# A change to a kernel

A Trainium2 kernel in raw Bass. Each change is traced through the code before it is run; then its result is given, and at the end why.

## The inputs

From the reference program:

~~~python
D_MODEL = 2048
BATCH = 1
SEQ = 512
DEPTH = 1
DEC_BATCH = 8
DEC_SEQ = 4
PAST_LEN = 4096
PAGE_SIZE = 128
N_MEM = 256
POOL_WIDTH = D_MODEL // 2
CONV_WIDTH = D_MODEL - POOL_WIDTH
POOL_WINDOWS = (2, 4, 8, 16)
N_POOL_GROUPS = len(POOL_WINDOWS)
POOL_GC = POOL_WIDTH // N_POOL_GROUPS
POOL_BUF = max(POOL_WINDOWS) - 1
CONV_K = 3
CONV_BUF = CONV_K - 1
N_CONV_HEADS = 8
IN_COLS = POOL_WIDTH + 3 * CONV_WIDTH
N_XHEADS = 4
XHEAD_DIM = D_MODEL // N_XHEADS
D_FF = 4 * D_MODEL
EPS = 1e-6
kernel_name = "hymba_pool_conv_memxattn_step"
_drawn_inputs = setup_inputs
def setup_inputs(seed: int = 0) -> dict:
    key = jax.random.key(seed)
    ks = jax.random.split(key, 24)
    f = jnp.float32
    n = lambda k, shape, s: jax.random.normal(k, shape, f) * s
    return {
        "x_prompt": n(ks[0], (BATCH, SEQ, D_MODEL), 1.0),
        "x_sample": n(ks[1], (DEC_BATCH, DEC_SEQ, D_MODEL), 1.0),
        "mem_prompt": n(ks[2], (BATCH, N_MEM, D_MODEL), 1.0),
        "cache_mem_k": n(ks[3], (DEPTH, DEC_BATCH, N_MEM, N_XHEADS, XHEAD_DIM), 1.0),
        "cache_mem_v": n(ks[4], (DEPTH, DEC_BATCH, N_MEM, N_XHEADS, XHEAD_DIM), 1.0),
        "state_pool": n(ks[5], (DEPTH, DEC_BATCH, POOL_BUF, POOL_WIDTH), 1.0),
        "state_conv": n(ks[6], (DEPTH, DEC_BATCH, CONV_BUF, CONV_WIDTH), 1.0),
        "norm_mix": 1.0 + n(ks[7], (DEPTH, D_MODEL), 0.05),
        "w_in": n(ks[8], (DEPTH, D_MODEL, IN_COLS), D_MODEL ** -0.5),
        "w_pool": n(ks[9], (DEPTH, N_POOL_GROUPS, POOL_GC, POOL_GC), POOL_GC ** -0.5),
        "pool_scale": 1.0 + n(ks[10], (DEPTH, POOL_WIDTH), 0.05),
        "conv_w": n(ks[11], (DEPTH, CONV_K, CONV_WIDTH), CONV_K ** -0.5),
        "w_out": n(ks[12], (DEPTH, D_MODEL, D_MODEL), D_MODEL ** -0.5),
        "norm_attn": 1.0 + n(ks[13], (DEPTH, D_MODEL), 0.05),
        "norm_mem": 1.0 + n(ks[14], (DEPTH, D_MODEL), 0.05),
        "w_q": n(ks[15], (DEPTH, D_MODEL, D_MODEL), D_MODEL ** -0.5),
        "w_k": n(ks[16], (DEPTH, D_MODEL, D_MODEL), D_MODEL ** -0.5),
        "w_v": n(ks[17], (DEPTH, D_MODEL, D_MODEL), D_MODEL ** -0.5),
        "w_o": n(ks[18], (DEPTH, D_MODEL, D_MODEL), D_MODEL ** -0.5),
        "norm_mlp": 1.0 + n(ks[19], (DEPTH, D_MODEL), 0.05),
        "w_up": n(ks[20], (DEPTH, D_MODEL, D_FF), D_MODEL ** -0.5),
        "w_down": n(ks[21], (DEPTH, D_FF, D_MODEL), D_FF ** -0.5),
        "norm_final": 1.0 + n(ks[22], (D_MODEL,), 0.05),
    }
def setup_inputs(seed=0):
    import zlib
    import numpy as np
    out = dict(_drawn_inputs(seed))
    spreads = {}
    factors = {'norm_attn': 8.0}
    for name, (base, spread) in spreads.items():
        noise = np.random.default_rng([zlib.crc32(name.encode()), seed]).standard_normal(out[name].shape)
        drawn = base * np.exp(spread * noise) if base else spread * noise
        out[name] = __import__('jax').numpy.asarray(drawn.astype(out[name].dtype))
    for name, factor in factors.items():
        out[name] = (out[name] * factor).astype(out[name].dtype)
    return out
~~~

## The kernel

This version passes the check below. Parts that the changes do not touch are left out, as marked.

~~~python
import concourse.bass as bass
from concourse import mybir
from contextlib import ExitStack, contextmanager
F32 = mybir.dt.float32
F32R = mybir.dt.float32r
ACT = mybir.ActivationFunctionType
ALU = mybir.AluOpType
AX = mybir.AxisListType
ds = bass.ds
P = 128
D = 2048
KT = D // P
SEQ, NB, DEC = 512, 8, 4
SAMPLE = NB * DEC
TOK = SEQ + SAMPLE
HALF = TOK // 2
CH = 8
MEM = 256
HEADS, HT = 4, 4
HD = HT * P
# ... lines 21 to 23 left out
POOL_LINE = PAD + SEQ + NB * (PAD + DEC)
# ... lines 25 to 32 left out
G_MIX, G_ATTN, G_MEM, G_MLP, G_FINAL = (KT * n for n in range(5))
POOL_SCALE = 5 * KT
CONV_W = POOL_SCALE + CH
ONES = CONV_W + 3 * CH
IDENT = ONES + P
INV = IDENT + P
# ... lines 39 to 45 stand in the diff
    ("pool_map", 2,  8,  8, 0,  0,  0,  0),
    ("pool_out", 16, 16, 0, 0,  0,  0,  0),
    ("conv_in", 48, 24,  8, 8,  8,  0,  0),
    ("conv_out", 16, 16, 16, 0, 0, 16, 16),
    ("q_proj",  32, 16,  0, 0,  0,  0,  0),
    ("attend_0", 0,  0, 10, 0,  8,  0,  0),
# ... lines 52 to 61 left out
def starts():
    at, out = dict.fromkeys(COUNTS, 0), {}
    for name, *adds in PHASES:
        out[name] = dict(at)
        for key, add in zip(COUNTS, adds):
            at[key] += add
# ... lines 68 to 72 left out
TURNS = 12
# ... lines 74 to 77 left out
class Steps:
    def __init__(self, eng, sem):
        self.eng, self.sem, self.base, self.n = eng, sem, 0, 0
    def did(self, ins):
        ins.then_inc(self.sem, 1)
# ... lines 83 to 85 left out
    def then(self, ins):
        self.did(ins)
        self.settle()
    @contextmanager
    def loop(self, first, last, each):
        before = self.base + self.n
        with self.eng.Fori(first, last) as i:
# ... lines 93 to 96 left out
def build(nc, weights, x_t, mem_t, params, cache_k, cache_v, pool_state, conv_state,
          y_t, k_t, v_out, pool_new, conv_new):
    ctx = ExitStack()
    with ctx:
# ... lines 101 to 106 left out
        a_at = room(KT * 2 * TOK * 4)
        b_at = room(CH * 2 * TOK * 4)
        A = at("inner_a", [P, KT, 2, TOK], F32R, a_at)
        B = at("inner_b", [P, CH, 2, TOK], F32R, b_at)
        MEMS = at("mem_split", [P, KT, 2, MEM], F32R, b_at)
        Q = at("queries", [P, KT, TOK], F32, b_at)
        a_half = a_at + CH * 2 * TOK * 4
        MEM_RAW = at("mem_raw", [P, KT, MEM], F32, a_half)
        Y = at("y_out", [P, KT, TOK], F32, a_at)
        X = at("residual", [P, KT, TOK], F32, room(KT * TOK * 4))
# ... lines 117 to 119 left out
        PAR = at("par", [P, PARAMS], F32, room(PARAMS * 4))
        RSTD = at("rstd", [P, TOK], F32, room(TOK * 4))
        SUMS = at("square_sums", [P, TOK], F32, room(TOK * 4))
        RSTDM = at("rstd_mem", [P, MEM + 2], F32, room((MEM + 2) * 4))
        t_at = room(5 * POOL_LINE * 4)
        TA, TB, TC, TD, TE = (at(f"temp_{n}", [P, POOL_LINE], F32, t_at + n * POOL_LINE * 4) for n in range(5))
# ... lines 126 to 133 left out
        KV = at("kv_heads", [P, 2, UNIT], F32, a_half)
        CACHE_A = at("cache_ring_a", [P, 2, GROUPS, 512], F32, a_half + 8192)
        PT = at("probs_turned", [P, 2, SEQ], F32, a_half + 24576)
        PS = at("sample_probs_turned", [P, 2, 2, P], F32, a_half + 28672)
        OS = at("sample_out", [P, 2, HD], F32, a_half + 30720)
        CACHE_T = at("cache_ring_t", [P, 2, GROUPS, 512], F32, t_at)
        PROBS = at("probs", [P, 12, MEM], F32, t_at)
        KEYS = at("keys_even", [P, UNIT], F32, t_at + 12288)
        assert cnew_at - t_at >= 16384 and CH * 2 * TOK * 4 >= 34816
        M = ctx.enter_context(nc.psum_tensor("psum_main", [P, 4, 512], F32))
        S = ctx.enter_context(nc.psum_tensor("psum_side", [P, 4, 512], F32))
        def sem(name):
            return ctx.enter_context(nc.semaphore(name))
# ... lines 147 to 149 left out
        units_used = sem("units_used")
# ... lines 151 to 156 left out
        squared = sem("squared")
        summed = sem("summed")
        sums_done = sem("sums_done")
        warm = sem("warm")
        var_ready = sem("var_ready")
        root_ready = sem("root_ready")
        y_ready = sem("y_ready")
# ... lines 164 to 170 stand in the diff
        pool_loaded = [sem(f"pool_loaded_{n}") for n in range(2)]
        pool_kept = sem("pool_kept")
        pool_stored = [sem(f"pool_stored_{n}") for n in range(2)]
        group_done = sem("group_done")
        conv_loaded = sem("conv_loaded")
# ... lines 176 to 184 left out
        probs_ready = sem("probs_ready")
        turned = sem("turned")
        turned_out = sem("turned_out")
# ... lines 188 to 193 left out
        def pool_map_out(c):
            return (M, S)[c // 2 % 2][:, 2 * (c % 2):2 * (c % 2) + 2, 0:HALF]
        def turned_at(item):
            return item % 2
        def cache_ring(n):
            return (CACHE_T if n < 2 * SETS else CACHE_A)[:, n % 2]
        def unit(name, extra, n):
            u = START[name]["units"] + n
            return extra + u // RING, u % RING
# ... lines 203 to 207 left out
        def _(sp):
# ... lines 209 to 212 left out
            for n, (k0, k1) in enumerate(MEM_PIECES):
                sp.dma_start(MEM_RAW[:, k0:k1, :], mem_v[:, k0:k1, :]).then_inc(mem_loaded[n], 16)
                if n != 1:
                    load(0, max(0, n - 1))
            with sp.Fori(1, UNITS // RING) as turn:
# ... lines 218 to 223 left out
            for t in range(0, KT, 2):
                sp.wait_ge(y_ready, KT + t + 2)
                sp.dma_start(y_t[1, :, t:t + 2, :], Y[:, t:t + 2, HALF:TOK]).then_inc(y_stored[1], 16)
            sp.wait_ge(y_stored[1], 16 * KT // 2)
        @block.gpsimd
# ... lines 229 to 236 stand in the diff
            with pool.Fori(0, KT // 2) as i:
                for j in range(2):
                    pool.wait_ge(psum_free, i * 2 + (j + 1))
                    pool.dma_start(k_t[i * 2 + j], (TC, TD)[j][:, 0:MEM]).then_inc(k_stored[j], 16)
            with pool.Fori(0, D // 512) as i:
                for j in range(2):
                    pool.wait_ge(v_staged, i * 2 + (j + 1))
                    pool.dma_start(v_out[i, j], (TC, TD)[j][:, 0:512]).then_inc(v_stored[j], 16)
            for c in range(CH):
                pool.wait_ge(pool_kept, c + 1)
                pool.dma_start(pool_new[c], PNEW[:, c % 2, :]).then_inc(pool_stored[c % 2], 16)
                if c + 2 < CH:
# ... lines 249 to 251 left out
            for j in range(2):
                pool.wait_ge(k_stored[j], 16 * KT // 2)
# ... lines 254 to 292 left out
            for t in range(0, KT, 4):
# ... lines 294 to 298 left out
            pool.wait_ge(y_stored[0], 16 * KT // 4)
        @block.scalar
        def _(act):
# ... lines 302 to 305 left out
            def convert_next(u):
                act.wait_ge(units_used, count(u))
                convert(later(u, RING))
# ... lines 309 to 311 left out
            def square(k, n, source, width):
                act.wait_ge(summed, n - 1)
                act.activation((TA, TB)[k % 2][:, 0:width], source, ACT.Square).then_inc(squared, 1)
            def round_a(t, gain):
                act.activation(A[:, t, 0, :], X[:, t, :], ACT.Identity, scale=PAR[:, gain + t:gain + t + 1]) \
# ... lines 317 to 319 left out
            act.wait_ge(par_loaded, 16)
            for n, (k0, k1) in enumerate(MEM_PIECES):
                act.wait_ge(mem_loaded[n], 16)
                for k in range(k0, k1):
                    act.activation(MEMS[:, k, 0, :], MEM_RAW[:, k, :], ACT.Identity,
# ... lines 325 to 346 stand in the diff
            with act.Fori(0, 8) as i:
                for j in range(4):
                    convert_next(unit("v_proj", i, j))
            root(1, RSTD[:, :])
            s0 = START["pool_in"]
            for c in range(CH):
                for n in range(2):
                    convert_next(unit("pool_in", 0, 2 * c + n))
                act.wait_ge(values, s0["values"] + c + 1)
                act.activation(B[:, c, 0, :], TE[:, 0:TOK], ACT.Copy).then_inc(rounded, 1)
            for g in range(4):
                if g % 2 == 0:
                    act.wait_ge(group_done, g // 2 + 1)
                else:
                    act.wait_ge(units_used, START["pool_map"]["units"] + g // 2 + 1)
# ... lines 362 to 365 left out
                if g % 2 == 1:
                    convert_next(unit("pool_map", 0, g // 2))
            def down(name, extra=0, groups=4):
                with act.Fori(0, groups) as i:
                    for j in range(4):
                        convert_next(unit(name, i + extra, j))
            def down_last(name, gain):
                s = START[name]
                for i in range(4):
                    for j in range(4):
                        t = i * 4 + j
                        convert_next(unit(name, i, j))
                        act.wait_ge(psum_free, t + (s["tiles"] + 1))
                        round_a(t, gain)
                        square(j, t + s["squares"], X[:, t, :], TOK)
            down("pool_out")
            s0 = START["conv_in"]
            for i in range(CH // 2):
                for j in range(2):
                    for n in range(6):
                        convert_next(unit("conv_in", i * 3, 6 * j + n))
                    act.wait_ge(values, i * 2 + (s0["values"] + j + 1))
                    act.activation(B[:, i * 2 + j, 0, :], TB[:, 0:TOK], ACT.Copy).then_inc(rounded, 1)
            down_last("conv_out", G_ATTN)
            root(2, RSTD[:, :])
            with act.Fori(0, 8) as i:
                for j in range(4):
                    convert_next(unit("q_proj", i, j))
            def attend(g):
                for j in range(2):
                    act.wait_ge(negmax_ready, 10 * g + j + 1)
                    for r in range(2):
                        e = 2 * j + r
                        act.activation(PROBS[:, e, :], S[:, 2 + j, r * MEM:r * MEM + MEM], ACT.Exp,
                                       bias=NEGMAX[:, e:e + 1], scale=SCALE,
                                       accum_out=ROWSUM[:, e:e + 1]).then_inc(exps, 1)
                for p in range(8):
                    act.wait_ge(negmax_ready, 10 * g + p + 3)
                    act.activation(PROBS[:, 4 + p, :], M[:, p % 4, 0:MEM], ACT.Exp, bias=NEGMAX[:, 4 + p:5 + p],
# ... lines 405 to 409 left out
                def high_samples(j):
                    item = TURNS * g + (6, 11)[j]
                    act.wait_ge(turned, item + 1)
                    act.activation(tiles[:, HT * j:HT * j + HT, 0, SEQ:TOK],
                                   S[:, turned_at(item), 0:P].rearrange("p (c n) -> p c n", c=HT),
# ... lines 415 to 427 left out
            def up(c):
                s = START["up_0"]
                for i in range(4):
                    for j in range(2):
                        for n in range(2):
                            convert_next(unit("up_0", i + c * 8, 2 * j + n))
                        act.wait_ge(values, c * 8 + i * 2 + (s["values"] + j + 1))
                        act.activation(B[:, i * 2 + j, 0, :], TB[:, 0:TOK], ACT.Copy).then_inc(rounded, 1)
            with act.Fori(0, FF_CHUNKS - 1) as c:
# ... lines 437 to 439 left out
            for h in range(2):
                s = START[f"final_{h}"]
                half = slice(h * HALF, h * HALF + HALF)
                for t in range(KT):
                    if h == 0 or t < KT - RING:
                        convert_next(unit(f"final_{h}", 0, t))
                    act.wait_ge(psum_free, s["tiles"] + t + 1)
                    square(t, t + s["squares"], X[:, t, half], HALF)
                    if h == 1 and t == 3:
                        root(4, RSTD[:, 0:HALF])
            root(5, RSTD[:, HALF:TOK])
        @block.vector
        def _(dve):
            steps = Steps(dve, dve_steps)
# ... lines 454 to 458 left out
            def convert_next(u):
                convert(later(u, RING))
            def add_squares(k, n, out, width):
                dve.wait_ge(squared, n + 1)
                dve.wait_ge(summed, n)
                dve.tensor_tensor(out[:, 0:width], out[:, 0:width], (TA, TB)[k % 2][:, 0:width], ALU.add) \
                    .then_inc(summed, 1)
            def rstd(n, source, out, flat):
                dve.wait_ge(sums_done, n + 1)
                dve.tensor_scalar(out, source, 1.0 / D, EPS, ALU.mult, ALU.add).then_inc(var_ready, 1)
                width = flat.shape[1]
                r, y, z = TC[:, 0:width], TD[:, 0:width], TE[:, 0:width]
                dve.wait_ge(root_ready, n + 1)
                steps.then(dve.reciprocal(y, r))
                steps.then(dve.tensor_tensor(z, y, y, ALU.mult))
                steps.then(dve.scalar_tensor_tensor(z, z, -0.5, flat, ALU.mult, ALU.mult))
                steps.then(dve.scalar_tensor_tensor(flat, z, 1.5, y, ALU.add, ALU.mult))
            def rstd_tokens(n, squares):
                dve.wait_ge(summed, squares)
                dve.wait_ge(sums_done, n + 1)
                steps.did(dve.memset(SUMS[:, :], 0.0))
                rstd(n, S[:, 0:2, 0:HALF], halves(RSTD[:, :]), RSTD[:, :])
            def low_a(t, count_rounded, gain):
                dve.wait_ge(rounded, count_rounded)
                dve.scalar_tensor_tensor(A[:, t, 1, :], X[:, t, :], PAR[:, ds(t + gain, 1)],
                                         A[:, t, 0, :].bitcast(F32), ALU.mult, ALU.subtract).then_inc(a_ready, 1)
# ... lines 485 to 491 stand in the diff
                    dve.wait_ge(rounded, k + 1)
                    dve.scalar_tensor_tensor(MEMS[:, k, 1, :], MEM_RAW[:, k, :], PAR[:, G_MEM + k:G_MEM + k + 1],
                                             MEMS[:, k, 0, :].bitcast(F32), ALU.mult, ALU.subtract) \
# ... lines 495 to 513 stand in the diff
                if j >= 2 or not isinstance(i, int) or i:
                    dve.wait_ge(k_stored[j % 2], i * 32 + 16 * (j // 2))
                product(unit("k_proj", i * 2, 2 * j + 1))
                dve.tensor_tensor((TC, TD)[j % 2][:, 0:MEM], M[:, j, 0:MEM], RSTDM[:, 0:MEM], ALU.mult) \
                    .then_inc(psum_free, 1)
                low_a(t, t + (s0["rounded"] + 1), G_MIX)
                add_squares(j, t + s0["squares"], SUMS, TOK)
                if more:
                    for n in (4, 5):
                        convert_next(unit("k_proj", i * 2, 2 * j + n))
            for j in range(4):
                key_tile(0, j)
            with dve.Fori(1, 3) as i:
                for j in range(4):
                    key_tile(i, j)
            for j in range(4):
                key_tile(3, j, j < 2)
            for j in range(2):
                dve.wait_ge(k_stored[j], 16 * KT // 2)
            for i in range(4):
                for n in range(8):
                    if n < 7:
                        convert_next(unit("v_proj", 2 * i, n))
                product(unit("v_proj", 2 * i, 7))
                for j in range(2):
                    if i:
                        dve.wait_ge(v_stored[j], 16 * i)
                    dve.tensor_scalar((TC, TD)[j][:, 0:512], M[:, 2 * (i % 2) + j, 0:512],
                                      RSTDM[:, MEM + j:MEM + j + 1], None, ALU.mult).then_inc(v_staged, 1)
                convert_next(unit("v_proj", 2 * i, 7))
# ... lines 544 to 547 left out
            steps.then(dve.memset(TA[:, :], 0.0))
# ... lines 549 to 551 left out
            for c in range(CH):
                w = WINDOWS[c // 2]
                ps = M[:, 2 * (c % 2):2 * (c % 2) + 2, 0:HALF]
                convert_next(unit("pool_in", 0, 2 * c))
                product(unit("pool_in", 0, 2 * c + 1))
                dve.wait_ge(values, c) if c else None
                steps.did(dve.tensor_tensor(TA[:, PAD:PAD + HALF], ps[:, 0, :], RSTD[:, 0:HALF], ALU.mult))
                steps.did(dve.tensor_tensor(TA[:, PAD + HALF:PAD + SEQ], ps[:, 1, 0:SEQ - HALF],
                                            RSTD[:, HALF:SEQ], ALU.mult))
                dve.tensor_tensor(own(TA)[:, :, PAD:PAD + DEC], by_row(ps[:, 1, SEQ - HALF:HALF]),
                                  by_row(RSTD[:, SEQ:TOK]), ALU.mult).then_inc(psum_free, 1)
                dve.wait_ge(pool_loaded[c % 2], 16 * (c // 2 + 1))
                steps.then(dve.tensor_copy(own(TA)[:, :, 0:PAD], by_row(PSTATE[:, c % 2, :])))
# ... lines 565 to 567 left out
                steps.then(dve.tensor_copy(PNEW[:, c % 2, 0:POOL_KEEP], TA[:, PAD + SEQ - POOL_KEEP:PAD + SEQ]))
                dve.tensor_copy(by_row(PNEW[:, c % 2, POOL_KEEP:]), own(TA)[:, :, PAD + DEC - POOL_KEEP:]) \
                    .then_inc(pool_kept, 1)
                total, spare, shift = TA, [TC, TD], 1
                while shift < w:
                    out, lo = spare[0], 2 * shift - 1
                    steps.then(dve.tensor_tensor(out[:, lo:POOL_LINE], total[:, lo:POOL_LINE],
                                                 total[:, lo - shift:POOL_LINE - shift], ALU.add))
# ... lines 576 to 578 left out
                steps.then(dve.tensor_tensor(TB[:, 0:w - 1], line(total)[:, 0:w - 1], PAR[:, INV:INV + w - 1],
                                             ALU.mult))
                steps.did(dve.tensor_tensor(TE[:, 0:w - 1], TB[:, 0:w - 1], line(TA)[:, 0:w - 1], ALU.subtract))
                steps.then(dve.scalar_tensor_tensor(TE[:, w - 1:SEQ], line(total)[:, w - 1:], 1.0 / w,
                                                    line(TA)[:, w - 1:], ALU.mult, ALU.subtract))
                dve.scalar_tensor_tensor(by_row(TE[:, SEQ:TOK]), own(total)[:, :, PAD:], 1.0 / w,
                                         own(TA)[:, :, PAD:], ALU.mult, ALU.subtract).then_inc(values, 1)
# ... lines 586 to 598 left out
            def add_to_residual(u, t, j):
                product(u)
                dve.tensor_tensor(halves(X[:, t, :]), M[:, 2 * (j % 2):2 * (j % 2) + 2, 0:HALF],
                                  halves(X[:, t, :]), ALU.add).then_inc(psum_free, 1)
# ... lines 603 to 622 left out
            steps.then(dve.memset(TC[:, 0:CPAD], 0.0))
            with steps.loop(0, CH // 2, 16) as i:
                for j in range(2):
                    c = i * 2 + j
                    def evacuate(n, out):
                        convert_next(unit("conv_in", i * 3, 6 * j + 2 * n))
                        product(unit("conv_in", i * 3, 6 * j + 2 * n + 1))
                        m = 2 * ((3 * j + n) % 2)
                        dve.tensor_tensor(halves(out[:, 0:TOK]), M[:, m:m + 2, 0:HALF], halves(RSTD[:, :]),
                                          ALU.mult).then_inc(psum_free, 1)
                        convert_next(unit("conv_in", i * 3, 6 * j + 2 * n + 1))
                    dve.wait_ge(values, c + s0["values"])
                    dve.wait_ge(b_ready, c + s0["b"])
                    evacuate(0, TA)
                    evacuate(1, TB)
                    dve.wait_ge(psum_free, i * 6 + (s0["tiles"] + 3 * j + 2))
                    steps.did(dve.tensor_tensor(TC[:, CPAD:CPAD + SEQ], TA[:, 0:SEQ], TB[:, 0:SEQ], ALU.mult))
                    steps.did(dve.tensor_tensor(own(TC)[:, :, CPAD:], by_row(TA[:, SEQ:TOK]),
                                                by_row(TB[:, SEQ:TOK]), ALU.mult))
                    steps.then(dve.tensor_copy(own(TC)[:, :, 0:CPAD], by_row(CSTATE[:, c, :])))
                    steps.did(dve.tensor_copy(CNEW[:, c, 0:CPAD], TC[:, SEQ:SEQ + CPAD]))
                    tap = lambda n: PAR[:, ds(c + (CONV_W + n * CH), 1)]
                    steps.then(dve.tensor_scalar(line(TD), line(TC, 2), tap(0), None, ALU.mult))
                    steps.then(dve.scalar_tensor_tensor(line(TD), line(TC, 1), tap(1), line(TD), ALU.mult, ALU.add))
                    steps.then(dve.scalar_tensor_tensor(line(TD), line(TC), tap(2), line(TD), ALU.mult, ALU.add))
                    dve.tensor_copy(by_row(CNEW[:, c, CPAD:]), own(TC)[:, :, DEC:]).then_inc(conv_kept, 1)
                    evacuate(2, TE)
                    dve.wait_ge(psum_free, i * 6 + (s0["tiles"] + 3 * j + 3))
                    dve.wait_ge(conv_kept, c + 1)
                    steps.then(dve.tensor_tensor(TB[:, 0:SEQ], TE[:, 0:SEQ], TD[:, CPAD:CPAD + SEQ], ALU.mult))
                    dve.tensor_tensor(by_row(TB[:, SEQ:TOK]), by_row(TE[:, SEQ:TOK]), own(TD)[:, :, CPAD:],
                                      ALU.mult).then_inc(values, 1)
                    dve.wait_ge(rounded, c + (s0["rounded"] + 1))
                    dve.tensor_tensor(B[:, c, 1, :], TB[:, 0:TOK], B[:, c, 0, :].bitcast(F32), ALU.subtract) \
# ... lines 657 to 659 left out
            with dve.Fori(0, KT // 2) as i:
                for j in range(2):
                    convert_next(unit("q_proj", i, 2 * j))
# ... lines 663 to 665 left out
                    convert_next(unit("q_proj", i, 2 * j + 1))
            def attend(g):
                s = START[f"attend_{g}"]
                def negmax(e, n, scores):
                    steps.then(dve.tensor_reduce(ROWMAX[:, e:e + n], scores, AX.X, ALU.max))
                    dve.tensor_scalar(NEGMAX[:, e:e + n], ROWMAX[:, e:e + n], -SCALE, None, ALU.mult) \
                        .then_inc(negmax_ready, 1)
                def sample_max(j):
                    dve.wait_ge(cache_used, key_set(2 * g + j, SETS))
                    negmax(2 * j, 2, S[:, 2 + j, :].rearrange("p (r m) -> p r m", r=2))
                def prompt_max(p):
                    dve.wait_ge(heads_scored, 8 * g + p + 1)
                    negmax(4 + p, 1, M[:, p % 4, 0:MEM])
                def normalise(e):
                    dve.wait_ge(exps, 12 * g + e + 1)
                    steps.then(dve.reciprocal(ROWINV[:, e:e + 1], ROWSUM[:, e:e + 1]))
                    dve.tensor_scalar(PROBS[:, e, :], PROBS[:, e, :], ROWINV[:, e:e + 1], None, ALU.mult) \
                        .then_inc(probs_ready, 1)
                def copy_turned_samples(j):
                    item = TURNS * g + (0, 5)[j]
                    dve.wait_ge(turned, item + 1)
                    if g or j:
# ... lines 688 to 702 stand in the diff
                        dve.wait_ge(turned, TURNS)
                    dve.tensor_copy(OS[:, r, :], S[:, 2 + r, :]).then_inc(os_copied, 1)
                tiles = A if g == 0 else B
                def low_prompt(c):
                    dve.wait_ge(rounded, s["rounded"] + (1, 2, 3, 5, 6, 7, 8, 10)[c])
                    dve.tensor_tensor(tiles[:, c, 1, 0:SEQ], M[:, c % 4, 0:SEQ],
                                      tiles[:, c, 0, 0:SEQ].bitcast(F32), ALU.subtract).then_inc(b_ready, 1)
                def low_samples(j):
                    dve.wait_ge(rounded, s["rounded"] + (4, 9)[j])
                    head = slice(HT * j, HT * j + HT)
                    dve.tensor_tensor(tiles[:, head, 1, SEQ:TOK],
                                      S[:, turned_at(TURNS * g + (6, 11)[j]), 0:P]
                                      .rearrange("p (c n) -> p c n", c=HT),
                                      tiles[:, head, 0, SEQ:TOK].bitcast(F32), ALU.subtract) \
                        .then_inc(turned_out, 1)
                sample_max(0)
                sample_max(1)
                for e in (0, 1):
                    normalise(e)
                for p in range(4):
                    prompt_max(p)
                    normalise(2 + p)
                copy_turned_samples(0)
                prompt_max(4)
                normalise(6)
                prompt_max(5)
                normalise(7)
# ... lines 730 to 739 stand in the diff
                low_prompt(1)
# ... lines 741 to 750 stand in the diff
                low_prompt(7)
            attend(0)
            down("o_proj_0")
            attend(1)
            down_last("o_proj_1", G_MLP)
            rstd_tokens(3, START["up_0"]["squares"])
            s0 = START["up_0"]
            def up(c):
                with dve.Fori(0, 4) as i:
                    for j in range(2):
                        n = c * 8 + i * 2
                        convert_next(unit("up_0", i + c * 8, 2 * j))
                        product(unit("up_0", i + c * 8, 2 * j + 1))
                        dve.wait_ge(values, n + (s0["values"] + j))
                        dve.scalar_tensor_tensor(halves(TA[:, 0:TOK]), M[:, 2 * j:2 * j + 2, 0:HALF], 0.0,
# ... lines 766 to 768 left out
                        dve.tensor_tensor(TB[:, 0:TOK], TA[:, 0:TOK], TA[:, 0:TOK], ALU.mult).then_inc(values, 1)
                        convert_next(unit("up_0", i + c * 8, 2 * j + 1))
                        dve.wait_ge(rounded, n + (s0["rounded"] + j + 1))
                        dve.tensor_tensor(B[:, i * 2 + j, 1, :], TB[:, 0:TOK], B[:, i * 2 + j, 0, :].bitcast(F32),
                                          ALU.subtract).then_inc(b_ready, 1)
            with dve.Fori(0, FF_CHUNKS - 1) as c:
# ... lines 775 to 777 left out
            def final_tile(h, i, j, more=True):
                t, u, half = i * 4 + j, unit(f"final_{h}", i, j), slice(h * HALF, h * HALF + HALF)
                product(u)
                dve.tensor_tensor(X[:, t, half], M[:, j, 0:HALF], X[:, t, half], ALU.add).then_inc(psum_free, 1)
                if more:
                    convert_next(u)
                n = t + START[f"final_{h}"]["squares"]
                dve.wait_ge(squared, n + 1)
                dve.wait_ge(summed, n)
                dve.tensor_tensor(SUMS[:, half], SUMS[:, half], (TA, TB)[j % 2][:, 0:HALF], ALU.add) \
                    .then_inc(summed, 1)
            def final_rstd(h):
                half = slice(h * HALF, h * HALF + HALF)
                rstd(4 + h, S[:, h, 0:HALF], RSTD[:, half], RSTD[:, half])
            def output(h, t):
                half = slice(h * HALF, h * HALF + HALF)
                dve.scalar_tensor_tensor(Y[:, t, half], X[:, t, half], PAR[:, ds(t + G_FINAL, 1)], RSTD[:, half],
                                         ALU.mult, ALU.mult).then_inc(y_ready, 1)
            with dve.Fori(0, 4) as i:
# ... lines 797 to 803 left out
            with dve.Fori(1, 3) as i:
# ... lines 805 to 811 left out
            for t in range(KT):
                output(1, t)
        @block.tensor
        def _(pe):
            ones, ident = PAR[:, ONES:ONES + P], PAR[:, IDENT:IDENT + P]
            def split_products(outs, weights_at, inner, first, last):
                passes = [(WHI, 0), (WHI, 1), (WLO, 0)]
                for n, (w, part) in enumerate(passes):
                    for out, moving in zip(outs, inner(part)):
                        ins = pe.matmul(out, weights_at(w), moving, start=first and n == 0,
                                        stop=last and n == len(passes) - 1)
                return ins
            def multiply(u, m, tiles, k0, first, last, ready=None):
                pe.wait_ge(split_ready, count(u))
                outs = [M[:, 2 * m + h, 0:HALF] for h in range(2)]
                for kk in range(CH):
# ... lines 828 to 830 left out
                    ins = split_products(
# ... lines 832 to 834 left out
                ins.then_inc(units_used, 1)
            def up_tile(name, extra, n, t, ready=None, between=None):
# ... lines 837 to 839 left out
                if between:
                    between()
                multiply(unit(name, extra, n + 1), m, A, CH, False, True, ready)
            def up(name, tiles, extra=0, t0=None, first=0):
                t0 = START[name]["tiles"] if t0 is None else t0
                with pe.Fori(first, tiles // 2) as i:
                    for j in range(2):
                        up_tile(name, i + extra, 2 * j, i * 2 + j + t0)
            def down(name, tiles, ready, extra=0, t0=None, apart=False):
# ... lines 849 to 857 left out
                with pe.Fori(1 if apart else 0, 4) as i:
                    group(i, range(4))
            def sum_squares(n, squares, halves=(0, 1)):
                pe.wait_ge(summed, squares)
                for h in halves:
                    ins = pe.matmul(S[:, h, 0:HALF], ones, SUMS[:, h * HALF:h * HALF + HALF], start=True, stop=True)
                ins.then_inc(sums_done, 1)
# ... lines 865 to 867 left out
            def key_tile(i, j, peeled, between=None):
                if not peeled:
                    pe.wait_ge(psum_free, i * 4 + (j - 3))
                for half in range(2):
                    u = unit("k_proj", i * 2, 2 * j + half)
                    pe.wait_ge(split_ready, count(u))
                    for kk in range(CH):
                        k = CH * half + kk
                        if peeled and j == 0:
                            pe.wait_ge(mem_ready, k + 1)
# ... lines 878 to 894 stand in the diff
            def value_tile(extra, i):
                for n in range(8):
                    u = unit("v_proj", extra, 8 * i + n)
                    pe.wait_ge(split_ready, count(u))
                    for kk in range(2):
                        for mt in range(2):
                            for x, (part, w) in enumerate(((0, WHI), (0, WLO), (1, WHI))):
                                ins = pe.matmul(M[:, 2 * i + mt, 0:512],
                                                MEMS[:, 2 * n + kk, part, mt * P:mt * P + P],
                                                w[:, u[1], kk * 512:kk * 512 + 512],
                                                start=(n + kk + x == 0), stop=(n == 7 and kk == 1 and x == 2))
                    ins.then_inc(units_used, 1)
            for i in range(2):
                pe.wait_ge(psum_free, KT - 2 + 2 * i)
# ... lines 909 to 913 left out
            pe.wait_ge(a_ready, KT)
# ... lines 915 to 920 left out
            for c in range(CH):
# ... lines 922 to 930 left out
                for kk in range(2):
                    pe.wait_ge(b_ready, 2 * g + kk + 1)
                    col = ((g % 2 * 2 + kk) * 2 + n) * P
                    ins = split_products(
                        [out[:, h, :] for h in range(2)], lambda w: w[:, u[1], col:col + P],
                        lambda part: [B[:, 2 * g + kk, part, h * HALF:h * HALF + HALF] for h in range(2)],
                        kk == 0, kk == 1)
                if n == 1:
                    ins.then_inc(units_used if g % 2 else group_done, 1)
            down("pool_out", B, ready_by(psum_free, lambda k: s0["tiles"] + max(5, k + 1)), apart=True)
            s1 = START["conv_in"]
            with pe.Fori(0, CH // 2) as i:
# ... lines 943 to 950 left out
            first_pair("q_proj", 2, START["q_proj"]["squares"], KT)
            def keys_of_caches(h, n):
                at, r = key_set(h, n), n // 2
                pe.wait_ge(cache_loaded[at % 2], 16 * (at // 2 + 1))
                for kk in range(2):
                    k = n % 2 * 2 + kk
                    for j in range(GROUPS):
                        ins = pe.matmul(S[32 * j:32 * j + 32, 2 + h % 2, r * MEM:r * MEM + MEM],
                                        Q[:, HT * h + k, SEQ:TOK], cache_ring(at)[:, j, kk * MEM:kk * MEM + MEM],
                                        start=k == 0, stop=k == HT - 1)
                ins.then_inc(cache_used, 1)
# ... lines 962 to 971 left out
            up("q_proj", KT, first=6)
            def attend(g):
                s = START[f"attend_{g}"]
                def prompt_scores(p):
                    j, tt = p // 4, p % 4
                    h = 2 * g + j
                    if tt == 0:
# ... lines 979 to 981 left out
                    elif p % 2 == 0:
                        pe.wait_ge(psum_free, s["tiles"] - 1 + p // 2)
                    for dk in range(HT):
                        keys = KV[:, 1, dk * MEM:dk * MEM + MEM] if j else KEYS[:, dk * MEM:dk * MEM + MEM]
                        ins = pe.matmul(M[:, p % 4, 0:MEM], Q[:, HT * h + dk, tt * P:tt * P + P], keys,
                                        start=dk == 0, stop=dk == HT - 1)
                    ins.then_inc(heads_scored, 1)
                def turn_bank(item):
                    item += TURNS * g
                    if item >= 2:
                        pe.wait_ge(turned_out, item - 1)
                    return S[:, turned_at(item), :]
                def turn_sample_probs(j):
                    pe.wait_ge(probs_ready, 12 * g + 2 * j + 2)
                    out = turn_bank((0, 5)[j])
                    for mt in range(2):
                        for r in range(2):
# ... lines 999 to 1012 stand in the diff
                        if j:
                            pe.wait_ge(os_copied, 4 * g + r + 1)
                        else:
                            pe.wait_ge(exps, 12 * g + 2 * r + 2)
                        pe.wait_ge(turned_out, TURNS * g + (1, 6)[j])
                    pe.wait_ge(cache_loaded[at % 2], 16 * (at // 2 + 1))
                    for i in range(GROUPS):
                        ins = pe.matmul(S[32 * i:32 * i + 32, 2 + r, :], PS[:, mt, r, 32 * i:32 * i + 32],
                                        cache_ring(at)[:, i, :], start=mt == 0, stop=mt == 1)
                    ins.then_inc(cache_used, 1)
                def turn_samples_out(j):
                    pe.wait_ge(os_copied, 4 * g + 2 * j + 2)
                    out = turn_bank((6, 11)[j])
                    for m in range(HT):
                        for r in range(2):
                            own = OWN + r * SAMPLE
                            ins = pe.matmul(out[:, m * SAMPLE:m * SAMPLE + SAMPLE], OS[:, r, m * P:m * P + P],
                                            PAR[:, own:own + SAMPLE], start=r == 0, stop=r == 1)
                    ins.then_inc(turned, 1)
                def prompt_out(c):
                    j, n = c // HT, c % HT
                    if n == 0:
                        pe.wait_ge(values_loaded[j], 16 * (g + 1))
                        pe.wait_ge(turned_out, TURNS * g + (5, 11)[j])
                    if j:
                        pe.wait_ge(b_ready, s["b"] + n + 1)
                    elif n == 0:
                        pe.wait_ge(exps, 12 * g + 12)
                    for mt in range(2):
                        col = mt * HD + n * P
                        ins = pe.matmul(M[:, c % 4, 0:SEQ], KV[:, j, col:col + P], PT[:, mt, :],
                                        start=mt == 0, stop=mt == 1)
                    ins.then_inc(pv_done, 1)
                for p in range(4):
                    prompt_scores(p)
                turn_sample_probs(0)
                prompt_scores(4)
                prompt_scores(5)
# ... lines 1051 to 1059 stand in the diff
                prompt_out(1)
                values_of_caches(1, 0)
# ... lines 1062 to 1072 stand in the diff
                prompt_out(7)
            def attended(g):
                def wait(k):
                    pe.wait_ge(b_ready, START[f"attend_{g}"]["b"] + max(6, k + 1))
                    if k in (0, HT):
                        pe.wait_ge(turned_out, TURNS * g + (12 if k else 7))
# ... lines 1079 to 1091 left out
            first_pair("up_0", 3, s2["squares"], 2 * KT)
            up("up_0", CH, first=1)
            down("down_0", B, ready_by(b_ready, lambda k: s2["b"] + k + 1))
            with pe.Fori(1, FF_CHUNKS - 1) as c:
# ... lines 1096 to 1100 left out
            def final_tile(h, i, j):
# ... lines 1102 to 1104 left out
                for k in range(CH):
                    if h == 0 and j == 0:
                        pe.wait_ge(b_ready, START[last]["b"] + k + 1)
                    ins = split_products([M[:, j, 0:HALF]], lambda w: w[:, u[1], k * P:k * P + P],
                                         lambda part: [B[:, k, part, h * HALF:h * HALF + HALF]],
                                         k == 0, k == CH - 1)
                ins.then_inc(units_used, 1)
            pe.wait_ge(psum_free, START["final_0"]["tiles"] - 1)
            with pe.Fori(0, 4) as i:
# ... lines 1114 to 1119 left out
            with pe.Fori(1, 4) as i:
# ... lines 1121 to 1123 left out
def layout(np, inputs):
# ... lines 1125 to 1128 left out
    def over_half(w):
        return w.reshape(CH, P, KT, P).transpose(2, 1, 0, 3).reshape(KT, P, UNIT)
    w_in, w_out, w_o = a["w_in"][0], a["w_out"][0], a["w_o"][0]
    w_up, w_down = a["w_up"][0], a["w_down"][0]
    half = CH * P
    def turned(v):
        return v.reshape(4, -1, *v.shape[1:])[::-1].reshape(v.shape)
    conv = over_all(w_in[:, half:]).reshape(3, CH, 2, P, UNIT)
    conv = conv[[1, 2, 0]].transpose(1, 0, 2, 3, 4).reshape(6 * CH, P, UNIT)
    units = [
        over_all(a["w_k"][0]),
        a["w_v"][0].reshape(8, 2, P, 4, 512).transpose(3, 0, 2, 1, 4).reshape(32, P, UNIT),
        over_all(turned(w_in[:, :half].T).T),
# ... lines 1142 to 1195 left out
~~~

## The check

Each version is built for the chip and then run in the instruction-level simulator with its race detector on. The run must end, and the outputs must be finite and agree with the reference within bounds. A version can fail by a data race, a semaphore race, a deadlock, NaN or inf, wrong values, a read of memory that it has not written, or a refusal by the build. The simulator fills memory that was never written with NaN and refuses most reads of bytes that still belong to an earlier tile. The race detector takes semaphore waits and drains, with what follows from them, as order. Queue order serves between TensorE's matmuls and transposes, except in the row-tile case below; on another engine it does not order a compute instruction's write after an earlier compute instruction's read, whatever the distance. It also counts as data races, when nothing orders them, two engines on one PSUM bank and 32-partition quadrant, reads included; two matmuls from different row tiles of one tiling mode into one bank and quadrant; and two Pool instructions in which different Q7 cores both read or both write the same 16 partitions, the cores being counted from each operand's start partition. A wait on an engine's compute instruction covers its earlier compute instructions. Most reads of SBUF or PSUM bytes last written under another tensor's name are refused, padding included.

## Change 1, to the kernel above

~~~diff
--- before.py
+++ after.py
@@ -39,7 +39,7 @@
 OWN = INV + PAD
 PARAMS = OWN + 2 * SAMPLE
 PHASES = [
-    ("mem",      0,  0, 16, 0,  0,  0, 16),
+    ("mem",      0,  0, 16, 0,  0,  0,  8),
     ("k_proj",  32, 16, 16, 0,  0, 16, 16),
     ("v_proj",  32,  0,  0, 0,  0,  0,  0),
     ("pool_in", 16,  8,  8, 8,  8,  0,  0),
@@ -164,7 +164,7 @@
         y_stored = [sem(f"y_stored_{n}") for n in range(2)]
         par_loaded = sem("par_loaded")
         mem_loaded = [sem(f"mem_loaded_{n}") for n in range(len(MEM_PIECES))]
-        x_loaded = [sem(f"x_loaded_{n}") for n in range(4)]
+        x_loaded = [sem(f"x_loaded_{n}") for n in range(KT // 2)]
         k_stored = [sem(f"k_stored_{n}") for n in range(2)]
         v_stored = [sem(f"v_stored_{n}") for n in range(2)]
         v_staged = sem("v_staged")
@@ -229,8 +229,10 @@
         def _(pool):
             x_v = x_t.rearrange("(k p) n -> p k n", p=P)
             pool.wait_ge(mem_loaded[len(MEM_PIECES) - 1], 16)
-            for n in range(4):
-                pool.dma_start(X[:, 4 * n:4 * n + 4, :], x_v[:, 4 * n:4 * n + 4, :]).then_inc(x_loaded[n], 16)
+            for n in range(KT // 2):
+                if n:
+                    pool.wait_ge(units_used, 4 * n - 2)
+                pool.dma_start(X[:, 2 * n:2 * n + 2, :], x_v[:, 2 * n:2 * n + 2, :]).then_inc(x_loaded[n], 16)
             pool.dma_start(CSTATE[:, :, :], conv_state).then_inc(conv_loaded, 16)
             for n in range(2):
                 pool.dma_start(PSTATE[:, n, :], pool_state[n]).then_inc(pool_loaded[n], 16)
@@ -325,22 +327,22 @@
                                    scale=PAR[:, G_MEM + k:G_MEM + k + 1]).then_inc(rounded, 1)
                 if n in (0, 2, 4):
                     convert((0, n // 2))
-            for k in range(KT):
+            for k in range(CH):
                 if k >= 2:
                     act.wait_ge(summed, k - 1)
-                act.activation((TA, TB)[k % 2][:, 0:MEM], MEM_RAW[:, k, :], ACT.Square).then_inc(squared, 1)
-                if k == 3:
+                act.activation((TA, TB)[k % 2][:, 0:2 * MEM].rearrange("p (a m) -> p a m", a=2),
+                               MEM_RAW[:, 2 * k:2 * k + 2, :], ACT.Square).then_inc(squared, 1)
+                if k == 1:
                     convert((0, 3))
-                elif k % 4 == 3:
-                    convert_next(unit("k_proj", 0, k // 4 - 1))
-            for n in (3,):
-                convert_next(unit("k_proj", 0, n))
+                elif k % 2 == 1:
+                    convert_next(unit("k_proj", 0, k // 2 - 1))
             root(0, RSTDM[:, :])
+            convert_next(unit("k_proj", 0, 3))
             for t in range(KT):
-                if t % 4 == 0:
-                    act.wait_ge(x_loaded[t // 4], 16)
+                if t % 2 == 0:
+                    act.wait_ge(x_loaded[t // 2], 16)
                 round_a(t, G_MIX)
-                square(t, t + KT, X[:, t, :], TOK)
+                square(t, t + CH, X[:, t, :], TOK)
                 if t < KT - 2:
                     for n in (4, 5):
                         convert_next(unit("k_proj", 0, 2 * t + n))
@@ -485,7 +487,7 @@
             def product(u):
                 dve.wait_ge(units_used, count(u))
             steps.did(dve.memset(SUMS[:, :], 0.0))
-            steps.then(dve.memset(RSTDM[:, 0:MEM], 0.0))
+            steps.then(dve.memset(TE[:, 0:2 * MEM], 0.0))
             dve.wait_ge(par_loaded, 16)
             for n, (k0, k1) in enumerate(MEM_PIECES):
                 for k in range(k0, k1):
@@ -495,19 +497,19 @@
                         .then_inc(mem_ready, 1)
                 if n in (0, 2, 4):
                     convert((0, n // 2))
-            for k in range(KT):
+            for k in range(CH):
                 dve.wait_ge(squared, k + 1)
                 if k:
                     dve.wait_ge(summed, k)
-                dve.tensor_tensor(RSTDM[:, 0:MEM], RSTDM[:, 0:MEM], (TA, TB)[k % 2][:, 0:MEM], ALU.add) \
+                dve.tensor_tensor(TE[:, 0:2 * MEM], TE[:, 0:2 * MEM], (TA, TB)[k % 2][:, 0:2 * MEM], ALU.add) \
                     .then_inc(summed, 1)
-                if k == 3:
+                if k == 1:
                     convert((0, 3))
-                elif k % 4 == 3:
-                    convert_next(unit("k_proj", 0, k // 4 - 1))
-            convert_next(unit("k_proj", 0, 3))
+                elif k % 2 == 1:
+                    convert_next(unit("k_proj", 0, k // 2 - 1))
             dve.wait_ge(warm, 1)
             rstd(0, S[:, 0, 0:MEM + 2], RSTDM[:, :], RSTDM[:, :])
+            convert_next(unit("k_proj", 0, 3))
             s0 = START["k_proj"]
             def key_tile(i, j, more=True):
                 t = i * 4 + j
@@ -688,15 +690,14 @@
                         dve.wait_ge(cache_used, value_set(2 * g, SETS) if j else value_set(1, SETS))
                     dve.tensor_copy(PS[:, :, :, :].rearrange("p a r n -> p (a r n)"), S[:, turned_at(item), :]) \
                         .then_inc(turned_out, 1)
-                def copy_turned(j):
-                    if g or j:
+                def copy_turned(j, tt):
+                    item = TURNS * g + (1, 7)[j] + tt
+                    if (g or j) and tt == 0:
                         dve.wait_ge(pv_done, HT * (2 * g + j))
-                    for tt in range(4):
-                        item = TURNS * g + (1, 7)[j] + tt
-                        dve.wait_ge(turned, item + 1)
-                        dve.tensor_copy(PT[:, :, tt * P:tt * P + P],
-                                        S[:, turned_at(item), 0:2 * P].rearrange("p (a b) -> p a b", a=2)) \
-                            .then_inc(turned_out, 1)
+                    dve.wait_ge(turned, item + 1)
+                    dve.tensor_copy(PT[:, :, tt * P:tt * P + P],
+                                    S[:, turned_at(item), 0:2 * P].rearrange("p (a b) -> p a b", a=2)) \
+                        .then_inc(turned_out, 1)
                 def copy_samples_out(j, r):
                     dve.wait_ge(cache_used, value_set(2 * g + j, 2 * r + 2))
                     if g and not j:
@@ -730,10 +731,14 @@
                 copy_samples_out(0, 0)
                 prompt_max(6)
                 normalise(8)
+                copy_turned(0, 0)
                 prompt_max(7)
-                for e in (9, 10, 11):
-                    normalise(e)
-                copy_turned(0)
+                normalise(9)
+                copy_turned(0, 1)
+                normalise(10)
+                copy_turned(0, 2)
+                normalise(11)
+                copy_turned(0, 3)
                 copy_samples_out(0, 1)
                 low_prompt(0)
                 copy_turned_samples(1)
@@ -741,10 +746,13 @@
                 low_prompt(2)
                 low_samples(0)
                 copy_samples_out(1, 0)
+                copy_turned(1, 0)
+                copy_turned(1, 1)
                 low_prompt(3)
-                copy_turned(1)
+                copy_turned(1, 2)
+                copy_turned(1, 3)
+                copy_samples_out(1, 1)
                 low_prompt(4)
-                copy_samples_out(1, 1)
                 low_prompt(5)
                 low_prompt(6)
                 low_samples(1)
@@ -878,17 +886,20 @@
                         ins = split_products([M[:, j, 0:MEM]], lambda w: w[:, u[1], kk * P:kk * P + P],
                                              lambda part: [MEMS[:, k, part, :]], k == 0, k == KT - 1)
                     ins.then_inc(units_used, 1)
-                    if half == 0 and between:
+                    if half == 1 and between:
                         between()
             def sum_memory():
-                pe.wait_ge(summed, KT)
-                pe.matmul(S[:, 0, 0:MEM], ones, RSTDM[:, 0:MEM], start=True, stop=True)
+                pe.wait_ge(summed, CH)
+                for a in range(2):
+                    pe.matmul(S[:, 0, 0:MEM], ones, TE[:, a * MEM:a * MEM + MEM], start=a == 0, stop=a == 1)
                 for j in range(2):
-                    ins = pe.matmul(S[:, 0, MEM + j:MEM + j + 1], RSTDM[:, j * P:j * P + P], ones[:, 0:1],
-                                    start=True, stop=True)
+                    for a in range(2):
+                        col = a * MEM + j * P
+                        ins = pe.matmul(S[:, 0, MEM + j:MEM + j + 1], TE[:, col:col + P], ones[:, 0:1],
+                                        start=a == 0, stop=a == 1)
                 ins.then_inc(sums_done, 1)
             for j in range(4):
-                key_tile(0, j, True, sum_memory if j == 3 else None)
+                key_tile(0, j, True, sum_memory if j == 2 else None)
             with pe.Fori(1, KT // 4) as i:
                 for j in range(4):
                     key_tile(i, j, False)
@@ -999,14 +1010,13 @@
                             col = (2 * mt + r) * P
                             ins = pe.transpose(out[:, col:col + P], PROBS[:, 2 * j + r, mt * P:mt * P + P], ident)
                     ins.then_inc(turned, 1)
-                def turn_probs(j):
-                    for tt in range(4):
-                        e = 4 + 4 * j + tt
-                        pe.wait_ge(probs_ready, 12 * g + e + 1)
-                        out = turn_bank((1, 7)[j] + tt)
-                        for mt in range(2):
-                            ins = pe.transpose(out[:, mt * P:mt * P + P], PROBS[:, e, mt * P:mt * P + P], ident)
-                        ins.then_inc(turned, 1)
+                def turn_probs(j, tt):
+                    e = 4 + 4 * j + tt
+                    pe.wait_ge(probs_ready, 12 * g + e + 1)
+                    out = turn_bank((1, 7)[j] + tt)
+                    for mt in range(2):
+                        ins = pe.transpose(out[:, mt * P:mt * P + P], PROBS[:, e, mt * P:mt * P + P], ident)
+                    ins.then_inc(turned, 1)
                 def values_of_caches(j, n):
                     at, r, mt = value_set(2 * g + j, n), n // 2, n % 2
                     if mt == 0:
@@ -1051,9 +1061,12 @@
                 values_of_caches(0, 0)
                 values_of_caches(0, 1)
                 prompt_scores(6)
+                turn_probs(0, 0)
                 prompt_scores(7)
-                turn_probs(0)
+                turn_probs(0, 1)
                 values_of_caches(0, 2)
+                turn_probs(0, 2)
+                turn_probs(0, 3)
                 values_of_caches(0, 3)
                 prompt_out(0)
                 turn_sample_probs(1)
@@ -1062,11 +1075,14 @@
                 prompt_out(2)
                 turn_samples_out(0)
                 values_of_caches(1, 1)
+                turn_probs(1, 0)
+                turn_probs(1, 1)
                 prompt_out(3)
-                turn_probs(1)
                 values_of_caches(1, 2)
+                turn_probs(1, 2)
+                turn_probs(1, 3)
+                values_of_caches(1, 3)
                 prompt_out(4)
-                values_of_caches(1, 3)
                 prompt_out(5)
                 prompt_out(6)
                 turn_samples_out(1)
~~~

### Trace

1. Hunks in order.
 - `PHASES`: "mem" squares go from 16 to 8, so START["k_proj"]["squares"] becomes 8.
 - `x_loaded`: 4 semaphores become 8.
 - Pool: X is loaded in 8 pieces of two rows, and pieces 1 to 7 wait for `units_used` at 4n-2.
 - Scalar: 8 double-width squares into TA/TB; `convert_next(unit("k_proj", 0, 3))` moves behind `root(0, ...)`; X waits go per pair.
 - Vector: the sum moves from RSTDM to TE[:, 0:512]; the unit 3 conversion moves behind `rstd(0, ...)`.
 - `copy_turned(j)` and `turn_probs(j)` are split per tt and interleaved in attend.
 - PE: `between` runs after half 1, at j == 2; `sum_memory` accumulates two slices of TE in S bank 0.

2. Squares count. `square(t, t + CH, ...)` waits for `summed` at n-1 = t+7. At t=0 that is 7: the sixth square (k=6, TA) has been added. At t=1 it is 8, which covers TB's k=7. `add_squares(j, t + s0["squares"])` waits for `squared` at t+9 and `summed` at t+8. At t=15 these are 24 and 23. The counts agree.

3. TE as sum buffer. Is it written before its first read? `steps.then(dve.memset(TE[:, 0:2 * MEM], 0.0))` writes columns 0 to 511 and settles. TE has POOL_LINE columns, more than SEQ = 512, so the slice fits. Each add waits for `summed` at k. `rstd` reuses TE as z only after `dve.wait_ge(sums_done, n + 1)`, and that increment is on the last PE matmul reading TE. The overlap is ordered.

4. RSTDM loses its memset. `rstd` writes all 258 columns from S[:, 0, 0:MEM + 2] before they are read. `sum_memory` fills 0:256 with a=0,1, then columns 256 and 257, each group closed before the next start. The Trainium skill's PSUM page says a start clears the bank's written-bits and not its data, so finished groups in S bank 0 keep their values.

5. Does the earlier `sum_memory` deadlock against the delayed unit 3 conversion? Four units are converted before any reuse, so the ring holds four. Units 4, 5 and 6 are converted at k=3, 5 and 7, which need `units_used` at 1, 2 and 3. PE tiles 0 to 2 use units 0 to 5, then wait for `summed` at 8. DVE reaches that at k=7 before blocking on unit 2. Unit 7 is needed only by tile 3, after `sum_memory`. No cycle lies here.

6. MEM_RAW shares bytes with A rows from 8 on. Scalar's squares read it, and `round_a` later writes there. The last square is followed through `squared`, `summed`, `sums_done` and `var_ready` by the root on Scalar, so the write is ordered after the reads.

7. Pool's new waits: `pool.wait_ge(units_used, 4 * n - 2)` gives 2, 6, 10, 14, 18, 22, 26 for n = 1 to 7. Viewed against Scalar alone: before t=2n Scalar has converted through unit 2(2n-1)+9 = 4n+7, so conversions on Scalar do not hold units 4n-3 and below. But the Pool queue has more work behind those waits.

8. What follows on Pool? After the X loop come the CSTATE and PSTATE loads and then `with pool.Fori(0, KT // 2)`, with `pool.wait_ge(psum_free, i * 2 + (j + 1))` and `pool.dma_start(k_t[...], ...).then_inc(k_stored[j], 16)`. The sequencer runs its stream in order, so no key store is issued until Pool has passed `units_used` at 26. Before the change the X loop held no wait, and the stores could follow freely.

9. Who needs the key stores? In DVE's `key_tile`, `if j >= 2 or not isinstance(i, int) or i:` leads to `dve.wait_ge(k_stored[j % 2], i * 32 + 16 * (j // 2))`. For i=0, j=0 and 1 nothing is awaited. For i=0, j=2 it is `k_stored[0]` at 16, the completion of the first key store. Directly before it in the body stands only `t = i * 4 + j`.

10. State when DVE stops at t=2. It has evacuated tiles 0 and 1, so `psum_free` is 2. Its conversions at t=0 made units 8 and 9, at t=1 units 10 and 11. PE waits `psum_free` at i*4+j-3: tile 4 needs 1, tile 5 needs 2, tile 6 needs 3. So PE can complete at most tiles 0 to 5, units 0 to 11, and `units_used` stops at 12. Unit 12 also lacks DVE's conversion, which sits later in t=2.

11. Pool in that state: n=1 (2), n=2 (6) and n=3 (10) pass; n=4 needs 14 and stays. Pool waits for PE; PE waits for `psum_free` 3 and unit 12 from DVE; DVE waits for `k_stored[0]` from Pool. Could something else raise one of these? `k_stored` is raised only by Pool's stores in the printed lines, `units_used` only by PE matmuls, and `psum_free` at this point by DVE's evacuations. Scalar does not help: it raises none of these, and its t=8 would need `x_loaded[4]`, the blocked piece. The cycle has no schedule-dependent escape.

12. Remaining places, briefly. In attend PE still produces items 0; 1 to 4; 5; 6; 7 to 10; 11 in that order, and DVE drains `turned_out` for 0 and 1 to 4 before 5. On PE, `turn_probs(1, 0)` and `(1, 1)` precede `prompt_out(3)`. DVE does `copy_turned(1, 0)` with `pv_done` at HT = 4 for g=0, j=1, and this is where another question arises: `pv_done` reaches 4 only at `prompt_out(3)`. PE turns items 7 and 8 before it; item 8 needs `turned_out` at 7, namely items 0 to 6, which DVE's `low_samples(0)` supplies without that wait. So `prompt_out(3)` can issue, DVE then copies item 7, and no cycle appears there. Some lines around are left out.

13. Weighing. The cycle of steps 8 to 11 is certain and is met during k_proj, before any of the attend work. Instructions will wait on each other for ever: Pool at `units_used` 14, DVE at `k_stored[0]` 16, PE at tile 6. The forecast is a deadlock.

Verdict before the run: it deadlocks (chance of passing: 3 in 100).

### Result

The version deadlocked.

~~~text
DeadlockException: Deadlock detected!
simulate(): machine quiescent with 6 timeline(s) still parked — deadlock:
  Core 0: PL waits for PE, PE waits for DVE, DVE waits for PL.
  The program has branches, so an instruction said to be still to come may never run.
  Core 0: PL is stuck at I-174 (DMACopy, kernel.py:235): units_used (Sem106) is 12 and must be >= 14. PE I-4626 (Matmult, kernel.py:829) adds 1 on each pass of its loop, and PE is stuck in that loop at I-12130; 157 more instructions would add to it.
  Core 0: PE is stuck at I-12130 (FusedRegOps, just before kernel.py:829): psum_free (Sem107) is 2 and must be >= 3. DVE I-1852 (TensorTensor, kernel.py:519) would add 1, but comes 1 instruction after I-1851, where DVE is stuck; 73 more instructions would add to it.
  Core 0: DVE is stuck at I-1851 (EventSemaphore, just before kernel.py:519): k_stored_0 (Sem136) is 0 and must be >= 16. PL I-198 (DMACopy, kernel.py:242) would add 16, but comes 11 instructions after I-174, where PL is stuck.
  Core 0: ACT is stuck at I-454 (Activation, kernel.py:316): summed (Sem114) is 10 and must be >= 11. DVE I-1857 (TensorTensor, kernel.py:466) would add 1, but comes 4 instructions after I-1851, where DVE is stuck; 33 more instructions would add to it.
  Core 0: SP is stuck at I-11967 (FusedRegOps, just before kernel.py:210): split_ready (Sem105) is 12 and must be >= 13. DVE I-1859 (TensorTensor, kernel.py:459) would add 1, but comes 5 instructions after I-1851, where DVE is stuck; 121 more instructions would add to it.
~~~

## Trying a fix

Steps 8 to 11 found it: PL sits at `units_used` 12 of 14, PE at `psum_free` 2 of 3, DVE at `k_stored_0` 0 of 16. A repair must issue tile 0's store before piece 4's wait; pieces 5 to 7 likewise need the stores of tiles 2, 4 and 6.

~~~diff
--- before.py
+++ after.py
@@ -230,15 +230,22 @@
             x_v = x_t.rearrange("(k p) n -> p k n", p=P)
             pool.wait_ge(mem_loaded[len(MEM_PIECES) - 1], 16)
-            for n in range(KT // 2):
+            def load_x(n):
                 if n:
                     pool.wait_ge(units_used, 4 * n - 2)
                 pool.dma_start(X[:, 2 * n:2 * n + 2, :], x_v[:, 2 * n:2 * n + 2, :]).then_inc(x_loaded[n], 16)
+            for n in range(4):
+                load_x(n)
             pool.dma_start(CSTATE[:, :, :], conv_state).then_inc(conv_loaded, 16)
             for n in range(2):
                 pool.dma_start(PSTATE[:, n, :], pool_state[n]).then_inc(pool_loaded[n], 16)
-            with pool.Fori(0, KT // 2) as i:
+            def store_keys(i):
                 for j in range(2):
                     pool.wait_ge(psum_free, i * 2 + (j + 1))
                     pool.dma_start(k_t[i * 2 + j], (TC, TD)[j][:, 0:MEM]).then_inc(k_stored[j], 16)
+            for i in range(4):
+                store_keys(i)
+                load_x(i + 4)
+            with pool.Fori(4, KT // 2) as i:
+                store_keys(i)
             with pool.Fori(0, D // 512) as i:
                 for j in range(2):
~~~

Piece i + 4 waits for tile 2i + 6, which needs tile 2i + 2 evacuated, hence the store of tile 2i, now issued before it. Store 2i + 1 needs only X piece i, and the conversions at t = 2i + 2 need piece i + 1, both already issued. All X waits keep their counts. The reordered attend phase has not yet run, and left-out Pool and Scalar lines there could hide a second fault; its printed waits close. Chance of passing: 84 in 100.

The patched version passed the check.

The run passed. It confirms that the cycle is gone and that no other fault shows, attend order included; the patched version was not run on a chip. The patch cures the fault by order of issue and keeps every paced X wait. The store of tile 2i + 2 now stands behind the wait for tile 2i + 6. The "must" in the sentence on the repair is too strict: dropping the waits of pieces 4 to 7 would also break the cycle, but it would give up their pacing. The forecast's doubt about left-out Pool and Scalar lines did not come true.

## Why change 1 failed

The rule comes from the code, and the message confirms it: a wait must not need work that follows it in its own stream. Before the change Pool's X loop held no wait, so nothing in it could hold back the key stores. A chip would hang too; the Trainium skill's page on debugging hangs names unsatisfiable semaphore waits as a cause, though no chip run is shown.

The trace in hindsight. Steps 8 to 11 decided it.

Step 2 is false in "the sixth square (k=6, TA) has been added": k=6 is the seventh square, and `summed` at 7 counts seven adds. The conclusion there is unaffected.

The failing run bears out step 5, since it got past `sum_memory`. Step 12's attend order was not reached by that run; the patched version ran it and passed.

To carry over. When a wait is added to an in-order queue, list what follows it on that queue and check that the awaited count can be reached without any of it; here the 14th unit needed a key store queued behind the wait.
